# A change to a kernel

A Trainium2 kernel in raw Bass. Each change is traced through the code before it is run; then its result is given, and at the end why.

## The inputs

From the reference program:

~~~python
D_MODEL = 1024
BATCH = 1
SEQ = 1024
DEPTH = 2
DEC_BATCH = 1
DEC_SEQ = 32
PAST_LEN = 512
CHUNK = 64
CONV_W = 4
A_HEADS = 8
A_DK = 128
A_DV = 128
A_QK = A_HEADS * A_DK
A_VW = A_HEADS * A_DV
A_CONV_CH = 2 * A_QK + A_VW
B_HEADS = 16
B_HD = 64
B_W = B_HEADS * B_HD
BAND_CHUNKS = 8
BAND_ROWS = BAND_CHUNKS * CHUNK
MAX_REL = 128
C_HEADS = 8
C_DK = 128
C_DV = 256
C_QK = C_HEADS * C_DK
C_VW = C_HEADS * C_DV
GATE_RANK = 16
GATE_TAU = 16.0
GLA_BLOCK = 16
MEM_LEN = 256
M_HEADS = 4
M_HD = 128
M_W = M_HEADS * M_HD
EPS = 1e-6
L0_SPLITS = (A_CONV_CH, A_HEADS, A_HEADS, A_VW, B_W, B_W, B_W, B_W)
L1_SPLITS = (C_QK, C_QK, C_VW, GATE_RANK, C_VW)
L0_IN = sum(L0_SPLITS)
L1_IN = sum(L1_SPLITS)
kernel_name = 'hybrid_streaming_encoder_step'
~~~

The reference program's inputs, by name, type and shape:

~~~text
x_prompt: float32 [1, 1024, 1024]
x_sample: float32 [1, 32, 1024]
mem_prompt: float32 [1, 256, 1024]
state_l0_gdn_conv: float32 [1, 3, 3072]
state_l0_gdn: float32 [1, 8, 128, 128]
cache_l0_band_k: float32 [1, 512, 16, 64]
cache_l0_band_v: float32 [1, 512, 16, 64]
cache_l0_mem_k: float32 [1, 256, 4, 128]
cache_l0_mem_v: float32 [1, 256, 4, 128]
state_l1_gla: float32 [1, 8, 128, 256]
cache_l1_mem_k: float32 [1, 256, 4, 128]
cache_l1_mem_v: float32 [1, 256, 4, 128]
l0_norm_g: float32 [1024]
l0_w_in: float32 [1024, 8208]
l0_conv_w: float32 [4, 3072]
l0_a_log: float32 [8]
l0_dt_bias: float32 [8]
l0_a_onorm_g: float32 [128]
l0_b_q_g: float32 [64]
l0_b_k_g: float32 [64]
l0_b_rel_bias: float32 [16, 257]
l0_w_out: float32 [2048, 1024]
l0_mnorm_g: float32 [1024]
l0_mem_norm_g: float32 [1024]
l0_w_mkv: float32 [1024, 1024]
l0_mk_g: float32 [128]
l0_w_mq: float32 [1024, 1024]
l0_mq_g: float32 [128]
l0_w_mo: float32 [512, 1024]
l1_norm_g: float32 [1024]
l1_w_in: float32 [1024, 6160]
l1_w_gate_up: float32 [16, 1024]
l1_gate_bias: float32 [1024]
l1_c_onorm_g: float32 [256]
l1_w_out: float32 [2048, 1024]
l1_mnorm_g: float32 [1024]
l1_mem_norm_g: float32 [1024]
l1_w_mkv: float32 [1024, 1024]
l1_mk_g: float32 [128]
l1_w_mq: float32 [1024, 1024]
l1_mq_g: float32 [128]
l1_w_mo: float32 [512, 1024]
~~~

## The kernel

This version passes the check below. Parts that the changes do not touch are left out, as marked.

~~~python
import math
from contextlib import ExitStack
import concourse.bass as bass
from concourse import mybir
F32 = mybir.dt.float32
ACT = mybir.ActivationFunctionType
ALU = mybir.AluOpType
AX = mybir.AxisListType
ds = bass.ds
D = 1024
KD = D // 128
NP, NS = 1024, 32
NTOK = NP + NS
TILES = 9
PAD = TILES * 128
CHUNK = 64
NCH = NP // CHUNK
# ... lines 18 to 23 left out
def wait(eng, sem, value):
    if not isinstance(value, int) or value > 0:
        eng.wait_ge(sem, value)
def semaphores(nc, ctx, prefix):
    made = []
    def sem(name):
        made.append(nc.alloc_semaphore(name=prefix + name))
        return made[-1]
# ... lines 32 to 38 left out
def load_ahead(sp, loads):
    for buf, src, loaded in loads:
        sp.dma_start(buf, src).then_inc(loaded, 16)
# ... lines 42 to 55 left out
MEM, M_H, M_D = 256, 4, 128
# ... lines 57 to 60 left out
        sem = semaphores(nc, ctx, "turn_")
# ... lines 62 to 68 left out
        g_ld, x_ld = sem("g_ld"), [sem(f"x_ld{t}") for t in range(TILES)]
# ... lines 70 to 74 left out
        def cols(t):
            return slice(128 * t, 128 * t + rows(t))
# ... lines 77 to 165 left out
def gdn(nc, ident, ones, eps, hT, W, w_ld, w_in, conv_w, conv_state, a_log, dt_bias, onorm_g, state_in,
        gate_rows, o_dram, conv_p, conv_s, state_p, state_s, mem, mem_layers, mem_T, xT, xT_dram, OF, S3, ahead):
    with ExitStack() as ctx:
        def sb(name, shape):
            return ctx.enter_context(nc.sbuf_tensor("gdn_" + name, shape, F32))
        sem = semaphores(nc, ctx, "gdn_")
# ... lines 172 to 218 left out
        pj = ctx.enter_context(nc.psum_tensor("gdn_pj", [128, 2, 512], F32))
        P3 = ctx.enter_context(nc.psum_tensor("gdn_P3", [128, 3, 512], F32))
# ... lines 221 to 239 left out
        p_step, tok_done, st_g, x_st, o_padded = sem("p_step"), sem("tok_done"), sem("st_g"), sem("x_st"), sem("o_padded")
        m_sq, m_root, m_rs, m_scaled, m_turn, m_ok, m_st = (sem("m_sq"), sem("m_root"), sem("m_rs"), sem("m_scaled"), sem("m_turn"),
                                                           sem("m_ok"), sem("m_st"))
# ... lines 243 to 255 left out
        ke_ok, kz_ok, qg_ok, w_done, w_out, u0_done, cu_ok = (sem("ke_ok"), sem("kz_ok"), sem("qg_ok"), sem("w_done"),
                                                             sem("w_out"), sem("u0_done"), sem("cu_ok"))
# ... lines 258 to 267 left out
        FILL_LAST = {"turn": 4, "k": 4, "q": 4, "qk": 3, "v": 3, "level": 2, "chain": 2, "ws": 2, "su": 0}
        PROJ_ENDS = [8 * (m + 1) for m in range(12)]
        MEM_ENDS = [16 * x + 12 + 4 * m for x in range(4) for m in range(2)]
        def places(fill):
            def steps_at(place, n=0):
                at = 0
                for name in ("turn", "k", "q", "qk", "v"):
                    at += fill[name]
                    if name == place:
                        return at
                if place == "level":
                    return at + fill["level"] * n
                at += fill["level"] * LAST + fill["chain"]
                return at + (fill["ws"] + fill["su"]) * n
# ... lines 282 to 299 left out
        with nc.Block() as block:
            @block.sync
            def _(sp):
# ... lines 303 to 396 left out
                for x in range(8):
# ... lines 398 to 400 left out
                    if x % 2:
# ... lines 402 to 411 stand in the diff
                sp.wait_ge(st_o, (H_A - 1) * 32)
            @block.tensor
            def _(pe):
# ... lines 415 to 452 left out
                def head(h, more, before):
                    steps = project(h + 1) if more else mem_steps()
                    FILL = FILL_NEXT if more else FILL_LAST
                    def fill(n):
                        for _ in range(n):
                            next(steps, None)
# ... lines 459 to 619 left out
            def _(act):
# ... lines 621 to 652 left out
                def head(h, more, before):
                    ends = PROJ_ENDS if more else MEM_ENDS
                    left = list(range(len(ends)))
                    FILL = FILL_NEXT if more else FILL_LAST
# ... lines 657 to 796 left out
            def _(dve):
# ... lines 798 to 814 left out
                def head(h, more, before):
# ... lines 816 to 820 left out
                    for a in range(2):
                        P = slice(64 * a, 64 * a + 64)
# ... lines 823 to 1110 left out
WINDOW = BAND + CHUNK
ROUNDS = TILES
# ... lines 1113 to 1116 left out
def band_weights(W, w_ld, w_in):
# ... lines 1118 to 1124 stand in the diff
        def sb(n, shape):
            return ctx.enter_context(nc.sbuf_tensor("band_" + n, shape, F32))
        sem = semaphores(nc, ctx, "band_")
# ... lines 1128 to 1163 left out
        pj = ctx.enter_context(nc.psum_tensor("band_pj", [128, 2, 512], F32))
# ... lines 1165 to 1173 left out
        b_half, barred = sem("b_half"), sem("barred")
# ... lines 1175 to 1181 stand in the diff
            if k == H_A - 1:
                return o_last[:, c0:c0 + w]
# ... lines 1184 to 1188 left out
        STREAM = (products(0, 0) + [("ck", 0)] + products(0, 1) + [("n", 0), ("n", 1)] + products(1, 0) + [("n", 2), ("n", 3), ("n", 4)]
                  + products(1, 1) + [("ko", 0), ("ko", 1), ("vt", 2), ("vt", 0), ("vt", 1)])
        J = len(STREAM)
        place = {job: m for m, job in enumerate(STREAM)}
        ends = [sum(FAST_K if kind in FAST else 1 for kind, _ in STREAM[:m + 1]) for m in range(J)]
        BY_DVE = [m for m, job in enumerate(STREAM) if job[0] in FAST_DVE or job in (("ko", 0), ("vt", 1))]
        BY_ACT = [m for m in range(J) if m not in BY_DVE]
# ... lines 1196 to 1221 left out
        FIRST, FILL, FIRST_LAST, FILL_LAST = 9, (2, 3, 7), 6, (2, 3, 5)
        def steps_at(d, first=FIRST, fill=FILL):
            return first + sum(fill) * d
# ... lines 1225 to 1238 left out
        with nc.Block() as block:
            @block.sync
            def _(sp):
# ... lines 1242 to 1321 left out
                for i in range(len(EARLY)):
                    early_store(sp, x_dram, x_stage, x_ld, x_st, e_add, e_done, W, late_ld, w_out, EARLY_ORDER[0], i)
# ... lines 1324 to 1331 stand in the diff
            @block.tensor
            def _(pe):
                def stream(n, p):
                    for m, (kind, i) in enumerate(STREAM):
# ... lines 1336 to 1386 left out
                    def fill(k):
                        for _ in range(k):
                            next(steps, None)
# ... lines 1390 to 1613 left out
            def _(dve):
# ... lines 1615 to 1667 left out
                DVE_JOBS = sorted([(ends[m], m) for m in BY_DVE] + [(ends[place["n", 1 if s < 2 else 4]] + after, J + s + h / 2)
# ... lines 1669 to 1826 left out
H_C, DV_C, RANK, TAU = 8, 256, 16, 16.0
# ... lines 1828 to 1831 left out
FAST = ("P1", "P5", "P6", "P3", "P7", "P2", "P4")
FAST_K = KD // 2
FAST_LEN = FAST_K * len(FAST)
FAST_ENDS = {name: FAST_K * (i + 1) for i, name in enumerate(FAST)}
FAST_ACT = ("P1", "P5", "P6", "P4")
FAST_DVE = ("P3", "P7", "P2")
# ... lines 1838 to 1846 left out
        mm = pe.matmul(bank[:, 0:w], left(name, k), right(name, k, unit[0], w),
                       start=name in ("P1", "P5", "P2") and k == 0, stop=k == FAST_K - 1, skip_group_check=True)
# ... lines 1849 to 1862 left out
        elif name in ("P6", "P3", "P7"):
# ... lines 1864 to 1914 left out
GLA_SLOT = {"q": 0, "k": 1, "z0": 2, "z1": 3}
GLA_FIRST = {"q": 0, "k": 1024, "z0": 4112, "z1": 4112 + 128}
GLA_VALUES, GLA_RANKS = 2048, 4096
RANK_COLS = 16
def gla_first(W):
    width = 256 + RANK_COLS
    return W[:, 0:3, :, :].rearrange("p j k n -> p (j k n)")[:, 0:KD * width].rearrange("p (k n) -> p k n", n=width)
def gla_weights(W, w_ld, w_in):
    w_cols = w_in.rearrange("(k p) n -> p k n", p=128)
    first = gla_first(W)
    return [(first[:, :, 0:256], w_cols[:, :, GLA_VALUES:GLA_VALUES + 256], w_ld[GLA_SLOT["q"]]),
# ... lines 1926 to 1932 stand in the diff
        def sb(n, shape):
            return ctx.enter_context(nc.sbuf_tensor("gla_" + n, shape, F32))
        sem = semaphores(nc, ctx, "gla_")
# ... lines 1936 to 1943 left out
        Wfirst = gla_first(W)
# ... lines 1945 to 1948 left out
        V = sb("V", [128, TILES, DV_C])
# ... lines 1950 to 1961 left out
        S = sb("S", [128, 2, DV_C])
        Ss = sb("Ss", [128, DV_C])
        Sn = sb("Sn", [128, DV_C])
        OR = sb("OR", [128, TILES, DV_C])
        lr = OR[:, :, 0:RANK]
# ... lines 1967 to 1971 left out
        gbc = sb("gbc", [128, 1])
        pj = ctx.enter_context(nc.psum_tensor("gla_pj", [128, 2, 512], F32))
        X = ctx.enter_context(nc.psum_tensor("gla_X", [128, 3, 512], F32))
# ... lines 1975 to 1986 stand in the diff
        t_made, w_made, f_done, f_copy, f_add = sem("t_made"), sem("w_made"), sem("f_done"), sem("f_copy"), sem("f_add")
# ... lines 1988 to 1996 left out
        SLOT, FIRST = GLA_SLOT, GLA_FIRST
        STRIDE = {"q": 128, "k": 128, "z0": 256, "z1": 256}
        PARTS_OF = {"v": ("v",), "z": ("z0", "z1"), "qk": ("q", "k")}
        FIRST_TILES = (4, 5, 6, 7, 8, 0, 1, 2, 3)
        FIRST_WAVE = 5
        T_OPS = 5
        ROUNDS = [(PP, (0, 1)), (X[:, 2, :], (2, 3)), (O[:, 0, :], (4, 5)), (O[:, 1, :], (6, 7)), (PP, (8,))]
# ... lines 2004 to 2014 left out
        def cols(t):
            return slice(128 * t, 128 * t + 128)
# ... lines 2017 to 2039 left out
        with nc.Block() as block:
            @block.sync
            def _(sp):
# ... lines 2043 to 2063 left out
                sp.dma_start(Wv[:, :, 0:128], w_cols[:, :, FIRST["z0"]:FIRST["z0"] + 128]).then_inc(w_ld[SLOT["z0"]], 16)
                sp.dma_start(gbias[:, :], gate_bias.rearrange("(h p) -> p h", p=128), allow_slow_non_contiguous=True).then_inc(par_ld, 16)
                sp.dma_start(onorm[:, :], onorm_g.rearrange("(h p) -> p h", p=128), allow_slow_non_contiguous=True).then_inc(par_ld, 16)
# ... lines 2067 to 2073 stand in the diff
                for kind in PARTS_OF["z"]:
                    load(1, kind)
# ... lines 2076 to 2103 left out
                for i in range(len(EARLY)):
                    early_store(sp, x_dram, x_stage, x_ld, x_st, e_add, e_done, W, late_ld, w_out, order, i)
                    if i == 3:
                        sp.wait_ge(st_o, (H_C - 1) * 32)
                    if i % 4 == 3:
# ... lines 2109 to 2116 stand in the diff
                    pe.wait_ge(w_ld[SLOT["q"]], 16)
                    pe.wait_ge(w_ld[SLOT["k"]], 16)
                    for half in (0, 1):
                        for m in range(FIRST_WAVE):
# ... lines 2121 to 2130 stand in the diff
                        A1, A2 = weights(n, p)
                        q = pairs_before(n, p)
                        for u in range(2):
                            def operands(name):
                                if u:
                                    return
                                if name == "P1":
                                    loaded(pe, n, p)
                                    if first and p == first:
                                        pe.wait_ge(t_made, T_OPS)
                                        pe.wait_ge(first_out, TILES)
# ... lines 2142 to 2146 left out
                def turn_values(h, r):
                    bank, tiles = ROUNDS[r]
# ... lines 2149 to 2160 left out
                def head(h, more, turned=True):
                    steps = (project(h + 1) if more else
# ... lines 2163 to 2165 left out
                    def fill(k):
                        for _ in range(k):
                            next(steps, None)
# ... lines 2169 to 2269 left out
            def _(act):
# ... lines 2271 to 2289 left out
                def head(h, more, turned=True):
# ... lines 2291 to 2342 left out
                    for t in range(TILES):
# ... lines 2344 to 2355 left out
                        if t % 3 == 2:
                            g = t // 3
                            act.wait_ge(o_sq, h * TILES + t + 1)
                            act.activation(rs[:, 3 * g:3 * g + 3], so[:, 3 * g:3 * g + 3], ACT.Ln, scale=1.0 / DV_C,
                                           bias=eps[:, 0:1]).then_inc(o_rs, 1)
                            act.wait_ge(o_rs, h * 6 + 2 * g + 1)
                            act.activation(rs[:, 3 * g:3 * g + 3], rs[:, 3 * g:3 * g + 3], ACT.Exp, scale=-0.5).then_inc(o_rs, 1)
                    jobs(LENGTH)
                    act.wait_ge(s_ok, h * TILES + TILES)
                    act.dma_start(state_p[ds(h, 1), :, :].rearrange("o d v -> d (o v)"), S[:, 0, :]).then_inc(st_p, 16)
                    act.dma_start(state_s[ds(h, 1), :, :].rearrange("o d v -> d (o v)"), Sn[:, :]).then_inc(st_s, 16)
                    if not more:
                        return
# ... lines 2369 to 2378 stand in the diff
                head(0, True, False)
# ... lines 2380 to 2386 left out
            def _(dve):
# ... lines 2388 to 2403 left out
                def head(h, more, last_projected=False):
                    late = [] if more else list(range(len(EARLY)))
                    lead, start, per_group, per_tile = EVERY if more else FINAL
                    left = sorted(ends_of(FAST_DVE)) if more else []
# ... lines 2408 to 2554 left out
def flat(ap):
    return ap.rearrange("b l h d -> (b l) (h d)")
def out_weights(W, loaded, w_out, n, k0=0, nk=16):
# ... lines 2558 to 2561 left out
def early_o(sp, o_dram, o_early, o_ld, c, k0=0, k1=8):
# ... lines 2563 to 2581 left out
def early_steps(pe, pj, free, features, o_ld, W, order, w_ld, added, done, first=8):
# ... lines 2583 to 2600 left out
def early_add(dve, i, pj, stage, x_ld, done, added):
    n, c = EARLY[i]
    w = EARLY_PARTS[c][1]
# ... lines 2604 to 2611 stand in the diff
        def sb(n, shape):
            return ctx.enter_context(nc.sbuf_tensor(f"fin{l}_{n}", shape, F32))
        sem = semaphores(nc, ctx, f"fin{l}_")
        xT = sb("xT", [128, KD, NTOK])
# ... lines 2616 to 2624 left out
        qg = sb("qg", [128, 1])
        lns = sb("lns", [128, 1])
        nm = sb("nm", [128, UN, 2])
        rsum = sb("rsum", [128, UN, 2])
        rinv = sb("rinv", [128, UN, 2])
        ps = ctx.enter_context(nc.psum_tensor(f"fin{l}_ps", [128, 8, 512], F32))
        oT = R[:, 8 * NTOK:].rearrange("p (k n) -> p k n", k=8)
        def room(at, n):
            return R[:, at:at + n]
        QN = room(0, 4 * NTOK).rearrange("p (h n) -> p h n", h=M_H)
        ZS = room(4 * NTOK, 4 * NTOK).rearrange("p (h n) -> p h n", h=M_H)
        O = room(8 * NTOK, 4 * NTOK).rearrange("p (h n) -> p h n", h=M_H)
        V = room(12 * NTOK, 2048).rearrange("p (r m n) -> p r m n", r=2, m=2)
# ... lines 2638 to 2651 left out
        acc2 = Wq[:, 0:NTOK]
        sq2 = [Wq[:, NTOK + 384 * i:NTOK + 384 * i + 384] for i in range(2)]
        rs2 = [Wq[:, NTOK + 768 + 384 * i:NTOK + 1152 + 384 * i] for i in range(2)]
        yS = [R[:, 1024 * i:1024 * i + 1024] for i in range(TILES)]
        o_ld, x_ld = [sem(f"o_ld{k}") for k in range(8)], [sem(f"x_ld{k}") for k in range(KD)]
# ... lines 2657 to 2666 left out
        o_done, o_ok, z_done, z_out, z_ok, gated = (sem("o_done"), sem("o_ok"), sem("z_done"), sem("z_out"), sem("z_ok"),
                                                    sem("gated"))
        m_done, m_new, m_sq, m_acc, m_sum, m_ln, m_rs, m_h = (sem("m_done"), sem("m_new"), sem("m_sq"), sem("m_acc"), sem("m_sum"),
# ... lines 2670 to 2688 left out
        def part_of(c):
            return slice(PARTS[c][0], PARTS[c][0] + PARTS[c][1])
        def cols(t):
            return slice(128 * t, 128 * t + rows(t))
        FIRST, FILL = (4, 4), (3, 3, 2)
        PER = sum(FILL)
        STREAM = [("z", c, h) for c in range(3) for h in range(M_H)]
        for c in range(3):
            STREAM += [("m", c, n) for n in range(KD)]
        if next_gain is not None:
            for c in range(3):
                at = STREAM.index(("m", c + 1, 2)) if c < 2 else len(STREAM)
# ... lines 2701 to 2706 stand in the diff
            t, b = u // 2, u % 2
            return t, 2 * b, rows(t), int(t == TILES - 1)
        with nc.Block() as block:
            @block.sync
            def _(sp):
                o_rows = o_dram.rearrange("(k p) t -> p k t", p=128)
                x_rows = x_in.rearrange("(k p) t -> p k t", p=128)
# ... lines 2714 to 2719 stand in the diff
                for k in range(8):
                    sp.dma_start(oT[:, k, :], o_rows[:, k, :]).then_inc(o_ld[k], 16)
                sp.dma_start(raw[:, :, :], k_raw.rearrange("(m p) d -> p m d", p=128)).then_inc(k_ld[0], 16)
                sp.dma_start(kg, mk_g.unsqueeze(0).to_broadcast([128, M_D])).then_inc(kg_ld, 16)
# ... lines 2724 to 2728 left out
                sp.dma_start(qg[:, :], mq_g.unsqueeze(1)).then_inc(g_ld, 16)
# ... lines 2730 to 2766 left out
            def _(pe):
# ... lines 2768 to 2778 left out
                def total(c):
                    pe.wait_ge(acc_ok, 18 + c + 1)
                    wait(pe, rooted, c)
                    pe.matmul(ps[:, 7, 0:PARTS[c][1]], ones[:, :], acc[:, part_of(c)], start=True, stop=True).then_inc(summed, 1)
                def rests():
# ... lines 2784 to 2791 stand in the diff
                        if name in ("P1", "P2", "P3"):
                            return fast_right(x, None, name, k, c0, w)
                        return {"P5": T1, "P6": T2, "P7": T3, "P4": T4}[name][:, k, c0:c0 + w]
# ... lines 2795 to 2797 left out
                for b, (n, r) in enumerate(BLOCKS):
                    if n < 4:
                        pe.wait_ge(late_ld[n], 16)
                        pe.wait_ge(late_ld[n + 1], 16)
# ... lines 2802 to 2807 left out
                    A1, A2 = half(n, r), half(n + 1, r)
# ... lines 2809 to 2814 stand in the diff
                            if b in (0, 3) and name in NEEDS[u]:
                                pe.wait_ge(t_made, T_SETS * r + NEEDS[u][name])
                            c0, w = unit_[0], fast_width(unit_, name)
                            bank = ps[:, step % 2, :]
                            for k in range(FAST_K):
                                left = fast_left(A1, A2, S4, name, k)
# ... lines 2821 to 2841 left out
                def sum_squares(i):
                    w = PARTS[i // M_H][1]
                    pe.wait_ge(q_sq, i + 1)
                    if i < 2:
                        pe.wait_ge(kt_ok, 4)
                        pe.wait_ge(rooted, 3)
                    else:
                        pe.wait_ge(q_ln, i - 1)
                    pe.matmul(ps[:, 6 + i % 2, 0:w], ones[:, :], qsq[i % 2][:, 0:w], start=True, stop=True).then_inc(q_sum, 1)
                for i in range(12):
# ... lines 2852 to 2860 left out
                    for k in range(KD):
                        mm = pe.matmul(ps[:, i % 3, 0:w], Wqt[:, h, k, :], hT[:, k, c0:c0 + w], start=k == 0, stop=k == KD - 1)
                    mm.then_inc(q_done, 1)
                    if i == 0:
# ... lines 2865 to 2879 stand in the diff
                            elif before == "m":
                                pe.wait_ge(m_new, 8 * bc + bx + 1)
# ... lines 2882 to 2891 left out
                        elif kind == "m":
# ... lines 2893 to 2895 left out
                            for k in range(M_H):
                                mm = pe.matmul(out[:, 0:w], Wo[:, k, 128 * x:128 * x + 128], O[:, k, c0:c0 + w],
                                               start=k == 0, stop=k == M_H - 1)
                                if k == M_H - 1:
# ... lines 2900 to 2907 stand in the diff
                    for _ in range(k):
                        next(steps, None)
# ... lines 2910 to 2921 left out
                def turn(u):
# ... lines 2923 to 2926 left out
                    for m in range(2):
                        for i in range(2):
                            at = 256 * m + 128 * i
                            mm = pe.transpose(ps[:, 2 + u % 2, at:at + r], E[0:r, u % 2, i, 128 * m:128 * m + 128], ident[0:r, 0:r])
                    mm.then_inc(et_done, 1)
                def values(u):
# ... lines 2933 to 2938 stand in the diff
                        for m in range(2):
# ... lines 2940 to 2948 stand in the diff
                    fill(FILL[0])
                    if u + 2 < UN:
# ... lines 2951 to 2955 left out
                def turn_y(t, ns):
                    r = rows(t)
                    for n in ns:
# ... lines 2959 to 2966 stand in the diff
                    for t in range(6):
                        pe.wait_ge(m_new, 8 * (t // 3) + 8)
# ... lines 2969 to 2975 left out
                    pe.wait_ge(m_new, 16 + KD - 1)
# ... lines 2977 to 2984 left out
            def _(act):
# ... lines 2986 to 3029 left out
                for i in range(12):
# ... lines 3031 to 3038 left out
                    act.activation(raw[:, i % 2, 0:w], ps[:, i % 3, 0:w], ACT.Copy).then_inc(q_raw, 1)
                    act.activation(qsq[i % 2][:, 0:w], ps[:, i % 3, 0:w], ACT.Square).then_inc(q_sq, 1)
# ... lines 3041 to 3043 left out
                left = list(range(len(STREAM)))
# ... lines 3045 to 3051 stand in the diff
                        if x == M_H - 1:
                            act.wait_ge(z_out, 4 * c + 4)
                            act.activation(ZS[:, :, part_of(c)], ZS[:, :, part_of(c)], ACT.Silu).then_inc(z_ok, 1)
                            act.preload_act_table_set("natural_log_exp_and_others")
                    elif next_gain is None:
                        return
# ... lines 3058 to 3064 stand in the diff
                        act.wait_ge(m_sum, c + 1)
                        wait(act, m_h, c - 1)
                        act.activation(rs2[c % 2][:, 0:w], src, ACT.Ln, scale=1.0 / D, bias=eps[:, 0:1]).then_inc(m_ln, 1)
                        act.wait_ge(m_ln, c + 1)
                        act.activation(rs2[c % 2][:, 0:w], rs2[c % 2][:, 0:w], ACT.Exp, scale=-0.5).then_inc(m_rs, 1)
# ... lines 3070 to 3104 left out
            def _(dve):
# ... lines 3106 to 3110 left out
                def normal(c, i, rstd, done):
                    c0, w = PARTS[c]
                    for k in range(KD):
                        mm = dve.scalar_tensor_tensor(hT[:, k, c0:c0 + w], xT[:, k, c0:c0 + w], g[:, i, k:k + 1], rstd[:, 0:w],
                                                      ALU.mult, ALU.mult)
                    mm.then_inc(done, 1)
# ... lines 3117 to 3149 left out
                def keep(g, b, u, name):
# ... lines 3151 to 3153 left out
                    src = ps[:, g % 2, 0:w]
# ... lines 3155 to 3163 left out
                def key_norm(i):
# ... lines 3165 to 3171 left out
                    dve.tensor_scalar(kss[:, 3, :], kss[:, 0, :], -0.5 / M_D, -0.5 * EPS, ALU.mult, ALU.add).then_inc(ks_fine, 1)
# ... lines 3173 to 3176 left out
                    dve.scalar_tensor_tensor(kss[:, 2, :], kss[:, 4, :], 1.5, kss[:, 2, :], ALU.add, ALU.mult).then_inc(ks_fine, 1)
                    dve.wait_ge(ks_fine, 4)
                    dve.tensor_tensor(keys, keys, kss[:, 2, :].unsqueeze(2).broadcast_to([128, 2 * M_H, M_D]), ALU.mult).then_inc(ks_new, 1)
# ... lines 3180 to 3186 stand in the diff
                        if name == "P1":
# ... lines 3188 to 3192 left out
                            sums(0, 3)
# ... lines 3194 to 3199 stand in the diff
                    elif b == 1 and u == 0:
# ... lines 3201 to 3241 left out
                for i, (n, c) in enumerate(TILES_):
# ... lines 3243 to 3251 left out
                    dve.tensor_tensor(xT[:, n, part_of(c)], xT[:, n, part_of(c)], ps[:, 3 * (n % 2) + c, 0:w], ALU.add).then_inc(x_new, 1)
# ... lines 3253 to 3258 left out
                for i in range(12):
                    c, h = i // M_H, i % M_H
                    w = PARTS[c][1]
                    dve.wait_ge(q_raw, i + 1)
# ... lines 3263 to 3280 stand in the diff
                def peak(u):
# ... lines 3282 to 3305 left out
                for u in range(UN + 1):
# ... lines 3307 to 3312 left out
                    jobs(steps_at(u) + FILL[0] + FILL[1])
                    if u:
# ... lines 3315 to 3320 stand in the diff
                        dve.wait_ge(y_turn, t + 1)
                        dve.tensor_copy(yS[t][0:rows(t), 512:1024], ps[0:rows(t), 2 * (t % 3) + 1, :]).then_inc(y_d, 1)
                    jobs(10000)
                    for t in range(6, TILES):
                        dve.wait_ge(y_turn, t + 1)
                        dve.tensor_copy(yS[t][0:rows(t), 512:1024], ps[0:rows(t), 2 * (t % 3) + 1, :]).then_inc(y_d, 1)
            @block.gpsimd
            def _(pool):
                for a, (n, c) in enumerate(ADDS):
# ... lines 3330 to 3333 left out
                    pool.tensor_tensor(acc[:, part_of(c)], acc[:, part_of(c)], sq[:, a % 2, 0:w], ALU.add).then_inc(acc_ok, 1)
# ... lines 3335 to 3344 stand in the diff
        cache_l1_mem_v, l0_norm_g, l0_w_in, l0_conv_w, l0_a_log, l0_dt_bias, l0_a_onorm_g, l0_b_q_g, l0_b_k_g,
        l0_b_rel_bias, l0_w_out, l0_mnorm_g, l0_mem_norm_g, l0_w_mkv, l0_mk_g, l0_w_mq, l0_mq_g, l0_w_mo, l1_norm_g,
        l1_w_in, l1_w_gate_up, l1_gate_bias, l1_c_onorm_g, l1_w_out, l1_mnorm_g, l1_mem_norm_g, l1_w_mkv, l1_mk_g,
# ... lines 3348 to 3351 left out
    state = "b h k v -> (b h) k v"
    def scratch(name, shape):
        return nc.dram_tensor(name, shape, F32).ap()
    o_dram = scratch("o_features", [2048, NTOK])
    gate_rows = scratch("gate_rows", [H_A, PAD])
    mem_T = [scratch(f"mem_features{l}", [D, MEM]) for l in range(2)]
    k_raw = [scratch(f"mem_keys{l}", [MEM, M_H * M_D]) for l in range(2)]
    bias_rows = scratch("bias_rows", [B_H, 768])
    xT = [scratch(f"x_features{i}", [D, NTOK]) for i in range(2)]
    x_in = (x_prompt.rearrange(group), x_sample.rearrange(group))
    y = (y_prompt.rearrange(group), y_sample.rearrange(group))
    with ExitStack() as ctx:
        ident = ctx.enter_context(nc.sbuf_tensor("ident", [128, 128], F32))
        hT = ctx.enter_context(nc.sbuf_tensor("hT", [128, KD, PAD], F32))
        ones = ctx.enter_context(nc.sbuf_tensor("ones", [128, 128], F32))
        eps = ctx.enter_context(nc.sbuf_tensor("eps", [128, 1], F32))
        sem = semaphores(nc, ctx, "w_")
        Wb = ctx.enter_context(nc.sbuf_tensor("Wb", [128, 4 * KD * 128], F32))
        W_head = Wb[:, :].rearrange("p (j k n) -> p j k n", j=4, k=KD)
# ... lines 3371 to 3376 stand in the diff
                turn_input(nc, ident, ones, eps, x_in, x_kept, l0_norm_g, hT, gdn_weights(W_head, gdn_ld, l0_w_in))
                gdn(nc, ident, ones, eps, hT, W_head, gdn_ld, l0_w_in, l0_conv_w, state_l0_gdn_conv.rearrange(group), l0_a_log, l0_dt_bias,
                    l0_a_onorm_g, state_l0_gdn.rearrange(state), gate_rows, o_dram, p_gdn_conv.rearrange(group),
                    s_gdn_conv.rearrange(group), p_gdn.rearrange(state), s_gdn.rearrange(state), mem_prompt.rearrange(group),
                    [(l0_w_mkv, l0_mem_norm_g, k_raw[0], mem_kv[0][1]), (l1_w_mkv, l1_mem_norm_g, k_raw[1], mem_kv[1][1])], mem_T, x_kept, xT[0], o_last, S3,
# ... lines 3382 to 3396 stand in the diff
        'l0_norm_g', 'l0_w_in', 'l0_conv_w', 'l0_a_log', 'l0_dt_bias', 'l0_a_onorm_g', 'l0_b_q_g', 'l0_b_k_g',
        'l0_b_rel_bias', 'l0_w_out', 'l0_mnorm_g', 'l0_mem_norm_g', 'l0_w_mkv', 'l0_mk_g', 'l0_w_mq', 'l0_mq_g',
        'l0_w_mo', 'l1_norm_g', 'l1_w_in', 'l1_w_gate_up', 'l1_gate_bias', 'l1_c_onorm_g', 'l1_w_out', 'l1_mnorm_g',
        'l1_mem_norm_g', 'l1_w_mkv', 'l1_mk_g', 'l1_w_mq', 'l1_mq_g', 'l1_w_mo']
# ... lines 3401 to 3419 left out
~~~

## The check

Each version is built for the chip and then run in the instruction-level simulator with its race detector on. The run must end, and the outputs must be finite and agree with the reference within bounds. A version can fail by a data race, a semaphore race, a deadlock, NaN or inf, wrong values, a read of memory that it has not written, or a refusal by the build. The simulator fills memory that was never written with NaN and refuses most reads of bytes that still belong to an earlier tile.

## Change 1, to the kernel above

~~~diff
--- before.py
+++ after.py
@@ -402,10 +402,11 @@
                         mem_rows(x)
                     if x == 1:
                         store_tails(H_A - 1)
-                    if x >= 6:
-                        load_ahead(sp, [ahead[j] for j in ((0, 1) if x == 6 else (2, 3))])
+                    if x == 6:
+                        load_ahead(sp, ahead[0:2])
                 sp.wait_ge(mk_st[0], 4 * 16)
                 sp.wait_ge(mk_st[1], 4 * 16)
+                load_ahead(sp, ahead[2:4])
                 sp.wait_ge(st_tail, H_A * 96)
                 sp.wait_ge(st_p, (H_A - 1) * 16)
                 sp.wait_ge(st_s, (H_A - 1) * 16)
@@ -1118,7 +1119,7 @@
     w_cols = w_in.rearrange("(k p) n -> p k n", p=128)
     return [(W[:, BAND_SLOT[j], :, :], w_cols[:, :, c:c + 128], w_ld[j]) for j, c in enumerate(BAND_COL)]
 def band(nc, ident, ones, eps, hT, W, w_ld, w_in, q_g, k_g, rel_bias, cache_k, cache_v, bias_rows,
-         o_dram, k_p, v_p, k_s, v_s, w_out, x_dram, early_ld, late_ld, rest_ld, o_last, S3, state_p, state_s):
+         o_dram, k_p, v_p, k_s, v_s, w_out, x_dram, early_ld, late_ld, rest_ld, x_st, o_last, S3, state_p, state_s):
     COL = BAND_COL
     w_cols = w_in.rearrange("(k p) n -> p k n", p=128)
     with ExitStack() as ctx:
@@ -1175,7 +1176,7 @@
         s_done, ns_ok, e_ok, ri_ok, p_ok = sem("s_done"), sem("ns_ok"), sem("e_ok"), sem("ri_ok"), sem("p_ok")
         et_done, et_a, et_d, o_done, of_ok = sem("et_done"), sem("et_a"), sem("et_d"), sem("o_done"), sem("of_ok")
         st_k, st_v, st_o, st_last = sem("st_k"), sem("st_v"), sem("st_o"), sem("st_last")
-        eo_ld, x_ld, x_st = [[sem("eo_ld0"), sem("eo_ld0b")], [sem("eo_ld1")], [sem("eo_ld2")]], [sem("x_ld0"), sem("x_ld1")], [sem("x_st0"), sem("x_st1")]
+        eo_ld, x_ld = [[sem("eo_ld0"), sem("eo_ld0b")], [sem("eo_ld1")], [sem("eo_ld2")]], [sem("x_ld0"), sem("x_ld1")]
         e_done, e_add = sem("e_done"), sem("e_add")
         def features(c, k):
             c0, w = EARLY_PARTS[c]
@@ -1324,8 +1325,6 @@
                     if i < PAIRS - 1:
                         sp.dma_start(hT[:, i, 0:NTOK], o_dram[1024 + 128 * i:1152 + 128 * i, :]).then_inc(rest_ld[0], 16)
                 pair(7, 1, None, False)
-                sp.wait_ge(x_st[0], 6 * 16)
-                sp.wait_ge(x_st[1], 6 * 16)
                 sp.wait_ge(st_k, PAIRS * 32)
                 sp.wait_ge(st_v, PAIRS * 32)
                 sp.wait_ge(st_last, 48)
@@ -1926,7 +1925,7 @@
             (first[:, :, 256:256 + RANK_COLS], w_cols[:, :, GLA_RANKS:GLA_RANKS + RANK_COLS], w_ld[GLA_SLOT["k"]]),
             (W[:, GLA_SLOT["z1"], :, :], w_cols[:, :, GLA_FIRST["z1"]:GLA_FIRST["z1"] + 128], w_ld[GLA_SLOT["z1"]])]
 def gla(nc, ident, ones, eps, hT, W, w_ld, w_in, w_up, gate_bias, onorm_g, state_in, o_dram, state_p, state_s,
-        w_out, x_dram, early_ld, late_ld, rest_ld):
+        w_out, x_dram, early_ld, late_ld, rest_ld, x_st, values_ahead):
     w_cols = w_in.rearrange("(k p) n -> p k n", p=128)
     COL = {"q": 0, "k": 1024, "v": 2048, "lr": 4096, "z": 4112}
     with ExitStack() as ctx:
@@ -1975,12 +1974,12 @@
         PP = ctx.enter_context(nc.psum_tensor("gla_PP", [128, 512], F32))
         O = ctx.enter_context(nc.psum_tensor("gla_O", [128, 2, 512], F32))
         Xf = X[:, :, :].rearrange("p b n -> p (b n)")
-        FB = [b[:, 0:DV_C + RANK] for b in (pj[:, 0, :], pj[:, 1, :], X[:, 0, :], X[:, 1, :], X[:, 2, :], PP, O[:, 0, :], O[:, 1, :])]
+        FB = [b[:, 0:DV_C + RANK] for b in (pj[:, 0, :], pj[:, 1, :], X[:, 0, :], X[:, 1, :], O[:, 0, :], PP, X[:, 2, :], O[:, 1, :], pj[:, 0, :])]
         PB = [X[:, 2, 0:DV_C], PP[:, 0:DV_C]]
         wv_ld, par_ld, masks, lr_turn, lr_ok = (sem("wv_ld"), sem("par_ld"), sem("masks"), sem("lr_turn"),
                                                        sem("lr_ok"))
         wg_ld, ss_ld = sem("wg_ld"), sem("ss_ld")
-        eo_ld, x_ld, x_st = [[sem("eo_ld0"), sem("eo_ld0b")], [sem("eo_ld1")], [sem("eo_ld2")]], [sem("x_ld0"), sem("x_ld1")], [sem("x_st0"), sem("x_st1")]
+        eo_ld, x_ld = [[sem("eo_ld0"), sem("eo_ld0b")], [sem("eo_ld1")], [sem("eo_ld2")]], [sem("x_ld0"), sem("x_ld1")]
         e_done, e_add = sem("e_done"), sem("e_add")
         first_half, first_done, first_out, padded, picked, z_ok, v_turn, v_ok = (sem("first_half"), sem("first_done"), sem("first_out"), sem("padded"), sem("picked"),
                                                                     sem("z_ok"), sem("v_turn"), sem("v_ok"))
@@ -2067,7 +2066,7 @@
                 sp.wait_ge(zeroed, 1)
                 load_gate(0)
                 load_state(0)
-                sp.wait_ge(first_done, TILES)
+                sp.wait_ge(first_done, TILES - 2)
                 for kind in PARTS_OF["qk"]:
                     load(0, kind)
                 after(0, 1)
@@ -2109,8 +2108,6 @@
                         c0, w = EARLY_PARTS[i // 4]
                         sp.wait_ge(e_done, i + 1)
                         sp.dma_start(hT[:, 0:6, c0:c0 + w], o_dram.rearrange("(k p) t -> p k t", p=128)[:, 8:14, c0:c0 + w]).then_inc(rest_ld[i // 4], 16)
-                sp.wait_ge(x_st[0], 6 * 16)
-                sp.wait_ge(x_st[1], 6 * 16)
             @block.tensor
             def _(pe):
                 def first_values():
@@ -2121,10 +2118,11 @@
                             for k in range(half * FAST_K, half * FAST_K + FAST_K):
                                 mm = pe.matmul(FB[m], hT[:, k, cols(FIRST_TILES[m])], Wfirst[:, k, :], start=k == 0, stop=k == KD - 1)
                             mm.then_inc(first_done if half else first_half, 1)
-                    for m in range(FIRST_WAVE, TILES):
-                        wait(pe, first_out, m - len(FB) + 1)
+                    for m in range(FIRST_WAVE + 2, TILES):
+                        if m == TILES - 1:
+                            pe.wait_ge(first_out, 3)
                         for k in range(KD):
-                            mm = pe.matmul(FB[m % len(FB)], hT[:, k, cols(FIRST_TILES[m])], Wfirst[:, k, :], start=k == 0, stop=k == KD - 1)
+                            mm = pe.matmul(FB[m], hT[:, k, cols(FIRST_TILES[m])], Wfirst[:, k, :], start=k == 0, stop=k == KD - 1)
                         mm.then_inc(first_done, 1)
                 def project(n, first=0):
                     for p in range(first, 3):
@@ -2369,10 +2367,14 @@
                     act.wait_ge(o_fin, h * 6 + 6)
                     for v in range(2):
                         act.dma_start(o_dram[ds(h * DV_C + 128 * v, 128), :], OF[:, v, :]).then_inc(st_o, 16)
-                for m, x in enumerate(FIRST_TILES):
-                    act.wait_ge(first_done, m + 1)
-                    act.activation(lr[:, x, :], FB[m % len(FB)][:, DV_C:DV_C + RANK], ACT.Copy)
-                    act.activation(V[:, x, :], FB[m % len(FB)][:, 0:DV_C], ACT.Copy).then_inc(first_out, 1)
+                for i, m in enumerate((5, 6, 0, 1, 2, 3, 4, 7, 8)):
+                    x = FIRST_TILES[m]
+                    if i < 2:
+                        act.wait_ge(values_ahead, i + 1)
+                    else:
+                        act.wait_ge(first_done, i - 1)
+                    act.activation(lr[:, x, :], FB[m][:, DV_C:DV_C + RANK], ACT.Copy)
+                    act.activation(V[:, x, :], FB[m][:, 0:DV_C], ACT.Copy).then_inc(first_out, 1)
                 for _, p, u, name in sorted(ends_of(FAST_ACT)):
                     if p:
                         take(0, p, u, name)
@@ -2604,8 +2606,8 @@
     dve.wait_ge(done, i + 1)
     dve.wait_ge(x_ld[i % 2], 16 * (i // 2 + 1))
     dve.tensor_tensor(stage[i % 2][:, 0:w], stage[i % 2][:, 0:w], pj[:, i % 2, 0:w], ALU.add).then_inc(added, 1)
-def finish_layer(nc, l, ident, ones, eps, hT, Wb, late_ld, rest_ld, w_out, w_mq, w_mo, mnorm_g, mq_g, o_dram,
-                 x_in, x_out, y_out, next_gain, k_raw, mk_g, kv_prompt, kv_sample, ahead):
+def finish_layer(nc, l, ident, ones, eps, hT, Wb, late_ld, rest_ld, x_st, w_out, w_mq, w_mo, mnorm_g, mq_g, o_dram,
+                 x_in, x_out, y_out, next_gain, k_raw, mk_g, kv_prompt, kv_sample, ahead, next_first=None):
     KT_, UN = 16, 2 * TILES
     PARTS = [(0, 384), (384, 384), (768, 288)]
     with ExitStack() as ctx:
@@ -2701,6 +2703,8 @@
                 STREAM.insert(at, ("s", c, 0))
         LEN = {"z": KD, "m": M_H, "s": 1}
         ends = [sum(LEN[kind] for kind, _, _ in STREAM[:i + 1]) for i in range(len(STREAM))]
+        def stream_bank(i):
+            return 6 + i % 2 if i else 5
         def steps_at(u):
             return sum(FIRST) + PER * u
         def unit(u):
@@ -2714,6 +2718,8 @@
                 wq, wo = w_mq.rearrange("(k p) n -> p k n", p=128), w_mo.rearrange("(k p) n -> p k n", p=128)
                 def load_x(n):
                     sp.dma_start(xT[:, n, :], x_rows[:, n, :]).then_inc(x_ld[n], 16)
+                sp.wait_ge(x_st[0], 6 * 16)
+                sp.wait_ge(x_st[1], 6 * 16)
                 for n in range(4):
                     load_x(n)
                 load_ahead(sp, [out_weights(slots[n], w_ld[n], w_out, n) for n in (4, 5)])
@@ -2784,8 +2790,7 @@
                     if l == 0:
                         pe.wait_ge(rest_ld[0], (PAIRS - 1) * 16)
                     else:
-                        for c in range(3):
-                            pe.wait_ge(rest_ld[c], 16)
+                        pe.wait_ge(rest_ld[0], 16)
                 def right(r):
                     x = inputs(r)
                     def of(name, k, c0, w):
@@ -2809,6 +2814,8 @@
                     of = right(r)
                     for u, unit_ in enumerate(UNITS_OF):
                         for name in FAST:
+                            if l and b == 0 and (u, name) in ((0, "P3"), (1, "P1")):
+                                pe.wait_ge(rest_ld[1 + u], 16)
                             wait(pe, x_add, step - 1)
                             if u == 0 and name in FAST_SUMS:
                                 pe.wait_ge(w_made, b * 4 + FAST_SUMS.index(name) + 1)
@@ -2865,15 +2872,13 @@
                         total(2)
                     if i >= 2:
                         sum_squares(i - 2)
-                sum_squares(10)
-                sum_squares(11)
                 def stream():
                     for i, (kind, c, x) in enumerate(STREAM):
-                        out = ps[:, 6 + i % 2, :]
+                        out = ps[:, stream_bank(i), :]
                         c0, w = PARTS[c]
-                        if i < 2:
+                        if i == 1:
                             pe.wait_ge(q_ln, 12)
-                        else:
+                        elif i:
                             before, bc, bx = STREAM[i - 2]
                             if before == "z":
                                 pe.wait_ge(z_out, 4 * bc + bx + 1)
@@ -2900,8 +2905,10 @@
                                     mm.then_inc(m_done, 1)
                                 yield
                         else:
-                            pe.wait_ge(m_acc, 7 * c + 7)
-                            pe.matmul(out[:, 0:w], ones[:, :], acc2[:, part_of(c)], start=True, stop=True).then_inc(m_sum, 1)
+                            pe.wait_ge(m_acc, 6 * c + 6)
+                            pe.matmul(out[:, 0:w], ones[:, :], acc2[:, part_of(c)], start=True, stop=False)
+                            pe.wait_ge(m_sq, 8 * c + 8)
+                            pe.matmul(out[:, 0:w], ones[:, :], sq2[1][:, 0:w], start=False, stop=True).then_inc(m_sum, 1)
                             yield
                 steps = stream()
                 def fill(k):
@@ -2933,6 +2940,8 @@
                     t, h0, r, q = unit(u)
                     pe.wait_ge(et_ok, u + 1)
                     pe.wait_ge(v_ld, 32)
+                    if u == 1:
+                        pe.wait_ge(z_out, 1)
                     if u >= 2:
                         pe.wait_ge(o_ok, u - 1)
                     for i in range(2):
@@ -2940,9 +2949,12 @@
                             mm = pe.matmul(ps[:, 4 + u % 2, 128 * i:128 * i + r], V[:, q, m, 128 * (h0 + i):128 * (h0 + i) + 128],
                                            ET[:, u % 2, m, i, 0:r], start=m == 0, stop=m == 1)
                     mm.then_inc(o_done, 1)
+                for i in (10, 11):
+                    fill(FIRST[0] // 2)
+                    sum_squares(i)
                 for u in range(2):
                     scores(u)
-                    fill(FIRST[u])
+                fill(FIRST[1])
                 for u in range(UN + 1):
                     if u < UN:
                         turn(u)
@@ -2959,8 +2971,19 @@
                         mm = pe.transpose(ps[0:r, 2 * (t % 3) + n // 4, 128 * (n % 4):128 * (n % 4) + 128], xT[:, n, cols(t)], ident[:, :])
                     return mm
                 if next_gain is not None:
-                    for _ in steps:
-                        pass
+                    fill(ends[-2] - steps_at(UN + 1))
+                    Wn, n_ld, n_done = next_first
+                    for ld in n_ld:
+                        pe.wait_ge(ld, 16)
+                    pe.wait_ge(o_ok, UN)
+                    pe.wait_ge(m_h, 1)
+                    for t in range(2):
+                        for k in range(KD):
+                            if t == 0 and k == KD // 2:
+                                for _ in steps:
+                                    pass
+                            mm = pe.matmul(ps[:, 5 - t, 0:Wn.shape[2]], hT[:, k, cols(t)], Wn[:, k, :], start=k == 0, stop=k == KD - 1)
+                        mm.then_inc(n_done, 1)
                 else:
                     fill(ends[-KD - 1] - steps_at(UN + 1))
                     pe.wait_ge(o_ok, UN)
@@ -3045,7 +3068,7 @@
                 def take(i):
                     kind, c, x = STREAM[i]
                     w = PARTS[c][1]
-                    src = ps[:, 6 + i % 2, 0:w]
+                    src = ps[:, stream_bank(i), 0:w]
                     if kind == "z":
                         act.wait_ge(z_done, 4 * c + x + 1)
                         act.activation(ZS[:, x, part_of(c)], src, ACT.Copy).then_inc(z_out, 1)
@@ -3058,7 +3081,9 @@
                     elif kind == "m":
                         act.wait_ge(m_new, 8 * c + x + 1)
                         if x:
-                            wait(act, m_acc, 7 * c + x - 2 if x > 2 else 7 * c)
+                            wait(act, m_acc, 6 * c + x - 2 if x > 2 else 6 * c)
+                        if x == 1:
+                            wait(act, m_sum, c)
                         dst = sq2[x % 2][:, 0:w] if x else acc2[:, part_of(c)]
                         act.activation(dst, xT[:, x, part_of(c)], ACT.Square).then_inc(m_sq, 1)
                     else:
@@ -3180,7 +3205,7 @@
                 if l == 0:
                     dve.wait_ge(rest_ld[0], (PAIRS - 1) * 16)
                 else:
-                    for c in range(3):
+                    for c in range(2):
                         dve.wait_ge(rest_ld[c], 16)
                 def between(b, u, name):
                     if b == 0 and u == 0:
@@ -3194,6 +3219,8 @@
                         elif name == "P3":
                             tokens(0, 0, 3)
                         else:
+                            if l and name == "P7":
+                                dve.wait_ge(rest_ld[2], 16)
                             tokens(0, 1, ("P7", "P2", "P4").index(name))
                     elif b == 0 and name == "P1":
                         tokens(0, 1, 3)
@@ -3263,18 +3290,28 @@
                     dve.wait_ge(q_rs, i + 1)
                     dve.scalar_tensor_tensor(QN[:, h, part_of(c)], raw[:, i % 2, 0:w], qg[:, 0:1], rs[:, i % 2, 0:w],
                                              ALU.mult, ALU.mult).then_inc(q_ok, 1)
-                left = list(range(len(STREAM)))
+                left, scales = list(range(len(STREAM))), []
+                def scale(count):
+                    for _ in range(min(count, len(scales))):
+                        c, k = scales.pop(0)
+                        w = PARTS[c][1]
+                        mm = dve.scalar_tensor_tensor(hT[:, k, part_of(c)], xT[:, k, part_of(c)], g[:, 1, k:k + 1], rs2[c % 2][:, 0:w],
+                                                      ALU.mult, ALU.mult)
+                        if k == KD - 1:
+                            mm.then_inc(m_h, 1)
                 def take(i):
                     kind, c, x = STREAM[i]
                     w = PARTS[c][1]
                     if kind == "m":
                         dve.wait_ge(m_done, 8 * c + x + 1)
-                        dve.tensor_tensor(xT[:, x, part_of(c)], xT[:, x, part_of(c)], ps[:, 6 + i % 2, 0:w], ALU.add).then_inc(m_new, 1)
+                        dve.tensor_tensor(xT[:, x, part_of(c)], xT[:, x, part_of(c)], ps[:, stream_bank(i), 0:w], ALU.add).then_inc(m_new, 1)
+                        scale(2)
                     elif kind == "s":
                         dve.wait_ge(z_done, 12)
                         dve.wait_ge(m_rs, c + 1)
                         dve.wait_ge(m_new, 8 * c + 8)
-                        normal(c, 1, rs2[c % 2], m_h)
+                        scale(KD)
+                        scales.extend((c, k) for k in range(KD))
                 def jobs(steps):
                     while left and ends[left[0]] <= steps:
                         take(left.pop(0))
@@ -3315,6 +3352,7 @@
                         out(u - 1)
                 if next_gain is not None:
                     jobs(10000)
+                    scale(KD)
                 else:
                     for t in range(6):
                         jobs(ends[-KD - 1] + M_H * t)
@@ -3335,10 +3373,10 @@
                 if next_gain is not None:
                     for c in range(3):
                         w = PARTS[c][1]
-                        for n in range(1, KD):
+                        for n in range(1, KD - 1):
                             pool.wait_ge(m_sq, 8 * c + n + 1)
                             if n > 1:
-                                pool.wait_ge(m_acc, 7 * c + n - 1)
+                                pool.wait_ge(m_acc, 6 * c + n - 1)
                             pool.tensor_tensor(acc2[:, part_of(c)], acc2[:, part_of(c)], sq2[n % 2][:, 0:w], ALU.add).then_inc(m_acc, 1)
 def hybrid_streaming_encoder_step(nc, x_prompt, x_sample, mem_prompt, state_l0_gdn_conv, state_l0_gdn,
         cache_l0_band_k, cache_l0_band_v, cache_l0_mem_k, cache_l0_mem_v, state_l1_gla, cache_l1_mem_k,
@@ -3371,6 +3409,8 @@
         gdn_ld, band_ld, gla_ld = ([sem(f"{x}{j}") for j in range(4)] for x in ("gdn", "band", "gla"))
         early_ld, late_ld = ([[sem(f"{x}{l}{n}") for n in range(4)] for l in range(2)] for x in ("early", "late"))
         rest_ld = [[sem(f"rest{l}{c}") for c in range(3)] for l in range(2)]
+        x_st = [[sem(f"x_st{l}{i}") for i in range(2)] for l in range(2)]
+        values_ahead = sem("values_ahead")
         mem_kv = [(flat(p_mem0_k), flat(p_mem0_v)), (flat(p_mem1_k), flat(p_mem1_v))]
         with nc.sbuf_tensor("o_last", [128, PAD], F32) as o_last, nc.sbuf_tensor("S3", [128, 3, 128], F32) as S3:
             with nc.sbuf_tensor("x_kept", [128, KD, PAD], F32) as x_kept:
@@ -3382,15 +3422,15 @@
                     band_weights(W_head, band_ld, l0_w_in))
             band(nc, ident, ones, eps, hT, W_head, band_ld, l0_w_in, l0_b_q_g, l0_b_k_g, l0_b_rel_bias, flat(cache_l0_band_k),
                  flat(cache_l0_band_v), bias_rows, o_dram, flat(p_band_k), flat(p_band_v), flat(s_band_k), flat(s_band_v),
-                 l0_w_out, xT[0], early_ld[0], late_ld[0], rest_ld[0], o_last, S3, p_gdn.rearrange(state),
+                 l0_w_out, xT[0], early_ld[0], late_ld[0], rest_ld[0], x_st[0], o_last, S3, p_gdn.rearrange(state),
                  s_gdn.rearrange(state))
-        finish_layer(nc, 0, ident, ones, eps, hT, Wb, late_ld[0], rest_ld[0], l0_w_out, l0_w_mq, l0_w_mo, l0_mnorm_g, l0_mq_g, o_dram,
+        finish_layer(nc, 0, ident, ones, eps, hT, Wb, late_ld[0], rest_ld[0], x_st[0], l0_w_out, l0_w_mq, l0_w_mo, l0_mnorm_g, l0_mq_g, o_dram,
                      xT[0], xT[1], None, l1_norm_g, k_raw[0], l0_mk_g, mem_kv[0], (flat(cache_l0_mem_k), flat(cache_l0_mem_v)),
-                     gla_weights(W_head, gla_ld, l1_w_in))
+                     gla_weights(W_head, gla_ld, l1_w_in), (gla_first(W_head), [gla_ld[GLA_SLOT[x]] for x in ("q", "k")], values_ahead))
         gla(nc, ident, ones, eps, hT, W_head, gla_ld, l1_w_in, l1_w_gate_up, l1_gate_bias, l1_c_onorm_g, state_l1_gla.rearrange(state),
             o_dram, p_gla.rearrange(state), s_gla.rearrange(state),
-            l1_w_out, xT[1], early_ld[1], late_ld[1], rest_ld[1])
-        finish_layer(nc, 1, ident, ones, eps, hT, Wb, late_ld[1], rest_ld[1], l1_w_out, l1_w_mq, l1_w_mo, l1_mnorm_g, l1_mq_g, o_dram,
+            l1_w_out, xT[1], early_ld[1], late_ld[1], rest_ld[1], x_st[1], values_ahead)
+        finish_layer(nc, 1, ident, ones, eps, hT, Wb, late_ld[1], rest_ld[1], x_st[1], l1_w_out, l1_w_mq, l1_w_mo, l1_mnorm_g, l1_mq_g, o_dram,
                      xT[1], None, y, None, k_raw[1], l1_mk_g, mem_kv[1], (flat(cache_l1_mem_k), flat(cache_l1_mem_v)), ())
 _INS = ['x_prompt', 'x_sample', 'mem_prompt', 'state_l0_gdn_conv', 'state_l0_gdn', 'cache_l0_band_k',
         'cache_l0_band_v', 'cache_l0_mem_k', 'cache_l0_mem_v', 'state_l1_gla', 'cache_l1_mem_k', 'cache_l1_mem_v',
~~~

### Trace

1. Hunks, in order.
- gdn SP: `ahead[2:4]` moves behind both `mk_st` waits.
- band, gla: `x_st` becomes a parameter; the `6 * 16` waits leave their SP tails.
- gla `FB`: nine entries; entries 4 and 6 swap banks, entry 8 is `pj[:, 0]`.
- gla SP: `first_done` target `TILES - 2`.
- gla PE: second loop covers m = 7, 8; m = 8 waits `first_out` 3.
- gla ACT: order (5, 6, 0, 1, 2, 3, 4, 7, 8); the first two wait `values_ahead`.
- finish_layer: `stream_bank`; SP waits `x_st` first; `rest_ld` waits split on PE and DVE.
- finish PE: `sum_squares(10, 11)` interleaved with stream item 0 (bank 5); "s" becomes two matmuls; `values(1)` waits `z_out`; new products into `ps[:, 5 - t]`.
- finish ACT, POOL: `m_acc` counts 6 per part; new `m_sum` wait.
- finish DVE: `normal` replaced by deferred `scale`.
- top: `x_st`, `values_ahead` allocated.

2. `ahead[2:4]` is issued later than before and behind two more waits; no printed increment of `mk_st` depends on it. Closed.

3. `x_st`. Each layer has its own pair, so 6·16 still counts twelve early stores, six per stage. finish's SP waits both before `load_x`, which orders the DRAM read. Does anything overwrite `x_stage` in SBUF while the last stores read it? finish's SP loads all follow the wait, so ACT and DVE writes that depend on them do too. Early DVE writes not gated by an SP load lie in omitted lines, as does the place of `x_stage`. This is a possible race, not shown.

4. Bank mapping across the phase boundary. gla allocates `pj` (2 banks), `X` (3), `PP` (1), `O` (2); finish allocates `ps` with 8. In allocation order: `pj` 0-1, `X` 2-4, `PP` 5, `O` 6-7. `FB[5]` = `PP` = bank 5, `FB[6]` = `X[:, 2]` = bank 4. finish writes t = 0 to bank 5 and t = 1 to bank 4; `FIRST_TILES[5]` = 0 and `FIRST_TILES[6]` = 1. Width is 256 + 16 = 272 on both sides, rows 128 (`rows(0)`, `rows(1)` are full tiles). Addresses and tiles agree.

5. Under which name are those bytes written? The writer is `pe.matmul(ps[:, 5 - t, 0:Wn.shape[2]], ...)`, on tensor `fin0_ps`, allocated in finish_layer's `ExitStack` and released when it returns. The first reader in gla is `act.activation(lr[:, x, :], FB[m][:, DV_C:DV_C + RANK], ACT.Copy)` with m = 5, on `gla_PP`, a tensor allocated afterwards. gla's PE now writes `FB[0..4]` in the first wave and `FB[7]`, `FB[8]`; `range(FIRST_WAVE + 2, TILES)` skips 5 and 6. No printed line writes `gla_PP` or `gla_X[:, 2]` before ACT's trips i = 0 and 1, which wait only on `values_ahead`. Other carried buffers (such as `hT`, `Wb`, `o_last`, `S3`) are allocated at top level and passed down; no PSUM tensor is. So the read takes bytes that still belong to `fin0_ps`, which the check refuses. This occurs on every schedule that reaches gla.

6. Does anything fail earlier, in finish layer 0? STREAM: 12 "z" (8 steps), 24 "m" (4 steps), 3 "s" (1 step): 195 steps. `steps_at(UN + 1)` = 8 + 8·19 = 160. `ends[-2]` = 194, so `fill(34)` leaves only ("s", 2). Step count before the unit loop: 2 + 2 + 4 = 8 = `sum(FIRST)`, exactly item 0. Counts hold.

7. Bank 5 for item 0. In the q loop `ps[:, i % 3]` uses 0-2 and `sum_squares` uses 6-7. Earlier users of bank 5 are the `x_new` adds, `3 * (n % 2) + c`; the last q products need the normed `hT` of part 2, which follows those adds. The next writer is `values(1)` into `4 + 1 % 2` = 5, behind `pe.wait_ge(z_out, 1)`. Item 1 (bank 7) waits `q_ln` 12; item 2 (bank 6) waits `z_out` 1 and follows item 1 on PE. Item 0's operand waits are in omitted lines. The group of item 0 stays open across `sum_squares`, whose `start=True` is on banks 6 and 7; the Trainium skill, PSUM — Partial Sum Buffer, says a first matmul clears bits only in its own bank. Closed.

8. Squares. POOL adds n = 1..6, so `m_acc` ends part c at 6c + 6. ACT x = 3 waits 6c + 1 (add of n = 1, same `sq2[1]`); x = 7 waits 6c + 5; x = 2 waits 6c, the earlier part's n = 6. x = 7 lands in `sq2[1]`, which PE reads after `m_sq` 8c + 8. The next write of `sq2[1]` is ("m", c + 1, 1), which waits `m_sum` c + 1. But ("s", c) is inserted at the index of ("m", c + 1, 2), after ("m", c + 1, 1). Is that a cycle? PE's "s" needs `m_acc` 6c + 6, `m_sq` 8c + 8 and item i − 2 = ("m", c + 1, 0) through `m_new`; none needs ACT's ("m", c + 1, 1). The remaining risk is ACT blocking there while PE awaits ACT's softmax work before reaching "s". For c = 0: ("m", 1, 1) ends at 96 + 40 = 136, "s" at 137. 136 = `steps_at(16)`. For ACT to take it, its `jobs` bound must reach 136; PE's step 137 is in the `fill(FILL[0])` after `turn(16)`, which needs exp of unit 16. ACT's `jobs` placement is omitted, so this cannot be settled. For c = 1 the steps are 169 and 170, past the unit loop.

9. Deferred `scale`. After ("s", 0) eight scalings are queued, two per following "m": done after ("m", 1, 5), `m_h` = 1. `rs2[0]` is rewritten for c = 2 behind `wait(act, m_h, 1)`. After ("s", 1) likewise; ("s", 2) is flushed by the final `scale(KD)`. `z_done` 12 was awaited before any `hT` write. The new products read `hT` columns 0-255 (part 0) behind `pe.wait_ge(m_h, 1)`; `m_h` rises in DVE order. Banks 4-5 are free behind `o_ok` UN. The mid-group "s" is item 38, bank 6. `Wn` is behind both `n_ld` waits. Closed.

10. `rest_ld` split applies to l = 1, after gla; which products touch which part is omitted.

11. gla counts. `first_done` reaches 5 + 2 = 7; ACT i = 2..8 waits 1..7 for m = 0..4, 7, 8. m = 8 reuses `pj[:, 0]` after `first_out` 3, the copy of m = 0. Loads over slots "q", "k" wait 7, after gla's last read of `Wfirst`. Consistent.

12. Weighing. The addresses, counts and waits match, so on address alone the change would pass. The read in step 5 is of `gla_PP` bytes written only under `fin0_ps`, and it is certain once gla starts. The possible deadlock of step 8 and race of step 3 would come earlier but rest on unseen lines. Expected first failure: a refused read of an earlier tile's PSUM data.

Verdict before the run: it reads memory that it has not written, or goes out of bounds (chance of passing: 36 in 100).

### Result

The version read memory that it had not written, or went out of bounds.

~~~text
RuntimeError: Attempt to read data for psum tensor gla_PP (id: 14) accessed memory that's potentially conflicting with
  - fin0_ps (line 2632, 
~~~

## Why change 1 failed

Another version passed the same check. Against the failing version:

~~~diff
--- before.py
+++ after.py
@@ -1925,7 +1925,7 @@
             (first[:, :, 256:256 + RANK_COLS], w_cols[:, :, GLA_RANKS:GLA_RANKS + RANK_COLS], w_ld[GLA_SLOT["k"]]),
             (W[:, GLA_SLOT["z1"], :, :], w_cols[:, :, GLA_FIRST["z1"]:GLA_FIRST["z1"] + 128], w_ld[GLA_SLOT["z1"]])]
 def gla(nc, ident, ones, eps, hT, W, w_ld, w_in, w_up, gate_bias, onorm_g, state_in, o_dram, state_p, state_s,
-        w_out, x_dram, early_ld, late_ld, rest_ld, x_st, values_ahead):
+        w_out, x_dram, early_ld, late_ld, rest_ld, x_st, values_ahead, two):
     w_cols = w_in.rearrange("(k p) n -> p k n", p=128)
     COL = {"q": 0, "k": 1024, "v": 2048, "lr": 4096, "z": 4112}
     with ExitStack() as ctx:
@@ -1972,9 +1972,9 @@
         pj = ctx.enter_context(nc.psum_tensor("gla_pj", [128, 2, 512], F32))
         X = ctx.enter_context(nc.psum_tensor("gla_X", [128, 3, 512], F32))
         PP = ctx.enter_context(nc.psum_tensor("gla_PP", [128, 512], F32))
-        O = ctx.enter_context(nc.psum_tensor("gla_O", [128, 2, 512], F32))
+        O = two
         Xf = X[:, :, :].rearrange("p b n -> p (b n)")
-        FB = [b[:, 0:DV_C + RANK] for b in (pj[:, 0, :], pj[:, 1, :], X[:, 0, :], X[:, 1, :], O[:, 0, :], PP, X[:, 2, :], O[:, 1, :], pj[:, 0, :])]
+        FB = [b[:, 0:DV_C + RANK] for b in (pj[:, 0, :], pj[:, 1, :], X[:, 0, :], X[:, 1, :], X[:, 2, :], O[:, 0, :], O[:, 1, :], PP, pj[:, 0, :])]
         PB = [X[:, 2, 0:DV_C], PP[:, 0:DV_C]]
         wv_ld, par_ld, masks, lr_turn, lr_ok = (sem("wv_ld"), sem("par_ld"), sem("masks"), sem("lr_turn"),
                                                        sem("lr_ok"))
@@ -2606,8 +2606,16 @@
     dve.wait_ge(done, i + 1)
     dve.wait_ge(x_ld[i % 2], 16 * (i // 2 + 1))
     dve.tensor_tensor(stage[i % 2][:, 0:w], stage[i % 2][:, 0:w], pj[:, i % 2, 0:w], ALU.add).then_inc(added, 1)
+class Banks:
+    def __init__(self, six, two):
+        self.six, self.two = six, two
+    def __getitem__(self, place):
+        rows_, bank, *rest = place
+        if bank in (4, 5):
+            return self.two[(rows_, bank - 4, *rest)]
+        return self.six[(rows_, bank if bank < 4 else bank - 2, *rest)]
 def finish_layer(nc, l, ident, ones, eps, hT, Wb, late_ld, rest_ld, x_st, w_out, w_mq, w_mo, mnorm_g, mq_g, o_dram,
-                 x_in, x_out, y_out, next_gain, k_raw, mk_g, kv_prompt, kv_sample, ahead, next_first=None):
+                 x_in, x_out, y_out, next_gain, k_raw, mk_g, kv_prompt, kv_sample, ahead, two, next_first=None):
     KT_, UN = 16, 2 * TILES
     PARTS = [(0, 384), (384, 384), (768, 288)]
     with ExitStack() as ctx:
@@ -2629,7 +2637,7 @@
         nm = sb("nm", [128, UN, 2])
         rsum = sb("rsum", [128, UN, 2])
         rinv = sb("rinv", [128, UN, 2])
-        ps = ctx.enter_context(nc.psum_tensor(f"fin{l}_ps", [128, 8, 512], F32))
+        ps = Banks(ctx.enter_context(nc.psum_tensor(f"fin{l}_ps", [128, 6, 512], F32)), two)
         oT = R[:, 8 * NTOK:].rearrange("p (k n) -> p k n", k=8)
         def room(at, n):
             return R[:, at:at + n]
@@ -2982,7 +2990,7 @@
                             if t == 0 and k == KD // 2:
                                 for _ in steps:
                                     pass
-                            mm = pe.matmul(ps[:, 5 - t, 0:Wn.shape[2]], hT[:, k, cols(t)], Wn[:, k, :], start=k == 0, stop=k == KD - 1)
+                            mm = pe.matmul(ps[:, 4 + t, 0:Wn.shape[2]], hT[:, k, cols(t)], Wn[:, k, :], start=k == 0, stop=k == KD - 1)
                         mm.then_inc(n_done, 1)
                 else:
                     fill(ends[-KD - 1] - steps_at(UN + 1))
@@ -3424,14 +3432,15 @@
                  flat(cache_l0_band_v), bias_rows, o_dram, flat(p_band_k), flat(p_band_v), flat(s_band_k), flat(s_band_v),
                  l0_w_out, xT[0], early_ld[0], late_ld[0], rest_ld[0], x_st[0], o_last, S3, p_gdn.rearrange(state),
                  s_gdn.rearrange(state))
+        two = ctx.enter_context(nc.psum_tensor("two", [128, 2, 512], F32))
         finish_layer(nc, 0, ident, ones, eps, hT, Wb, late_ld[0], rest_ld[0], x_st[0], l0_w_out, l0_w_mq, l0_w_mo, l0_mnorm_g, l0_mq_g, o_dram,
                      xT[0], xT[1], None, l1_norm_g, k_raw[0], l0_mk_g, mem_kv[0], (flat(cache_l0_mem_k), flat(cache_l0_mem_v)),
-                     gla_weights(W_head, gla_ld, l1_w_in), (gla_first(W_head), [gla_ld[GLA_SLOT[x]] for x in ("q", "k")], values_ahead))
+                     gla_weights(W_head, gla_ld, l1_w_in), two, (gla_first(W_head), [gla_ld[GLA_SLOT[x]] for x in ("q", "k")], values_ahead))
         gla(nc, ident, ones, eps, hT, W_head, gla_ld, l1_w_in, l1_w_gate_up, l1_gate_bias, l1_c_onorm_g, state_l1_gla.rearrange(state),
             o_dram, p_gla.rearrange(state), s_gla.rearrange(state),
-            l1_w_out, xT[1], early_ld[1], late_ld[1], rest_ld[1], x_st[1], values_ahead)
+            l1_w_out, xT[1], early_ld[1], late_ld[1], rest_ld[1], x_st[1], values_ahead, two)
         finish_layer(nc, 1, ident, ones, eps, hT, Wb, late_ld[1], rest_ld[1], x_st[1], l1_w_out, l1_w_mq, l1_w_mo, l1_mnorm_g, l1_mq_g, o_dram,
-                     xT[1], None, y, None, k_raw[1], l1_mk_g, mem_kv[1], (flat(cache_l1_mem_k), flat(cache_l1_mem_v)), ())
+                     xT[1], None, y, None, k_raw[1], l1_mk_g, mem_kv[1], (flat(cache_l1_mem_k), flat(cache_l1_mem_v)), (), two)
 _INS = ['x_prompt', 'x_sample', 'mem_prompt', 'state_l0_gdn_conv', 'state_l0_gdn', 'cache_l0_band_k',
         'cache_l0_band_v', 'cache_l0_mem_k', 'cache_l0_mem_v', 'state_l1_gla', 'cache_l1_mem_k', 'cache_l1_mem_v',
         'l0_norm_g', 'l0_w_in', 'l0_conv_w', 'l0_a_log', 'l0_dt_bias', 'l0_a_onorm_g', 'l0_b_q_g', 'l0_b_k_g',
~~~

finish_layer writes the first values of tiles 0 and 1 with `pe.matmul(ps[:, 5 - t, 0:Wn.shape[2]], ...)` into `fin0_ps`, which its `ExitStack` frees on return. gla allocates `gla_PP` afterwards, and `range(FIRST_WAVE + 2, TILES)` covers only m = 7 and 8. ACT's first trip (m = 5, `FB[5]` = `PP`) waits only on `values_ahead`, then reads bytes last written under `fin0_ps`; likely the reader is the `lr[:, x, :]` copy. The deciding rule comes from the check and its message: most reads of bytes that still belong to an earlier tensor are refused, this one among them. In the kernel before the change `range(FIRST_WAVE, TILES)` wrote both entries under gla's names, and the copies waited on `first_done`.

The repair allocates `two` at top level. `Banks` sends banks 4 and 5 there, and `ps[:, 4 + t]` puts tile 0 in `two[:, 0]` and tile 1 in `two[:, 1]`. With `O = two` these are `FB[5]` and `FB[6]`. Banks still total 8: 6 + 2, and 2 + 3 + 1 + 2. This is a cure: one live tensor spans writer and reader.

The Trainium skill, PSUM — Partial Sum Buffer, says nothing resets PSUM data within a process, so the written values would stay in their banks on the chip. Harm would depend on whether `gla_PP` lands on bank 5 and `gla_X`'s third bank on bank 4, which is not printed; not run.

The trace in hindsight. Step 5 decided it, by the right cause. Step 4's bank numbers, and step 12's "The addresses, counts and waits match", rested on a guessed allocation order; `fin0_ps` spans all 8 banks, so the message does not confirm bank 5. Steps 3, 7, 8 and 10 rested on left-out lines. The passing version keeps the moved `x_st` waits, `wait(act, m_sum, c)` and the `rest_ld` split unchanged, so the race doubted in step 3 and the deadlock doubted in step 8 did not appear in the simulator; that settles nothing about the chip.

To carry over. When a product moves into an earlier phase and its PSUM result is read in the next, check that writer and reader use one tensor allocated above both phases; a semaphore and a matching bank number under two tensor names do not satisfy the check.
